# A change to a kernel

A Trainium2 kernel in Tile. Each change is traced through the code before it is run; then its result is given, and at the end why.

## The inputs

From the reference program:

~~~python
D_MODEL = 1024
BATCH = 1
SEQ = 2048
DEPTH = 1
DEC_BATCH = 1
DEC_SEQ = 1024
PAST_LEN = 128
CONV_WIDTH = 512
CONV_KERNEL = 31
N_HEADS = 4
HEAD_DIM = 64
V_DIM = 2 * HEAD_DIM
ATTN_WIDTH = N_HEADS * V_DIM
QK_WIDTH = N_HEADS * 2 * HEAD_DIM
ROPE_THETA = 10000.0
Q_BLOCK = 128
ALPHA = (2.0 * DEPTH) ** 0.25
BETA = (8.0 * DEPTH) ** -0.25
LN_EPS = 1e-5
SPLIT_SIZES = (CONV_WIDTH, CONV_WIDTH, CONV_WIDTH,
               QK_WIDTH, QK_WIDTH, ATTN_WIDTH,
               ATTN_WIDTH,
               D_MODEL, D_MODEL)
IN_WIDTH = sum(SPLIT_SIZES)
SPLIT_POINTS = tuple(int(v) for v in np.cumsum(SPLIT_SIZES)[:-1])
kernel_name = "hybrid_conformer_diffattn_encoder"
_first_inputs = setup_inputs
_narrow_inputs = setup_inputs
~~~

The reference program's inputs, by name, type and shape:

~~~text
x_prompt: float32 [1, 2048, 1024]
x_sample: float32 [1, 1024, 1024]
w_in: float32 [1, 1024, 5632]
b_in: float32 [1, 5632]
conv_dw: float32 [1, 31, 512]
conv_dw_b: float32 [1, 512]
conv_ln_g: float32 [1, 512]
conv_ln_b: float32 [1, 512]
w_conv_proj: float32 [1, 512, 1024]
b_conv_proj: float32 [1, 1024]
lam_q1: float32 [1, 64]
lam_k1: float32 [1, 64]
lam_q2: float32 [1, 64]
lam_k2: float32 [1, 64]
subln_g: float32 [1, 128]
w_attn_o: float32 [1, 512, 1024]
w_out: float32 [1, 1024, 1024]
b_out: float32 [1, 1024]
ln_g: float32 [1, 1024]
ln_b: float32 [1, 1024]
~~~

## The kernel

This version passes the check below. Parts that the changes do not touch are left out, as marked.

~~~python
import math
from collections import defaultdict
from contextlib import ExitStack
import numpy as np
import concourse.bass as bass
import concourse.tile as tile
from concourse import mybir
from concourse._compat import with_exitstack
F32 = mybir.dt.float32
F32R = mybir.dt.float32r
AF = mybir.ActivationFunctionType
ALU = mybir.AluOpType
PSUM = bass.MemoryType.PSUM
DRAM = bass.MemoryType.DRAM
P = 128
DM = 1024
KT = DM // P
CW = 512
CT = CW // P
TAPS = 31
HALO = (TAPS - 1) // 2
NH = 4
HD = 64
TB = 1024
LENS = (2048, 1024)
LAM_INIT = 0.8 - 0.6 * math.exp(-0.3 * 0)
ALPHA = 2.0 ** 0.25
EPS = 1e-5
SCALE = 1.0 / math.sqrt(HD)
KAPPA = 2.0 ** -11
LAGS = (8, 8)
NE = 8
CONV_N = TB + 16
NST = NH * sum(LENS) // P
ROOT_MAX = 1.8446742e19
GLU_A, GLU_B, CGATE, Q, K, V, AGATE, MCONV, MATTN = 0, 2, 4, 6, 8, 10, 12, 14, 18
@with_exitstack
def encoder_kernel(ctx: ExitStack, tc: tile.TileContext, t: dict):
    nc = tc.nc
    const = ctx.enter_context(tc.tile_pool(name="const", bufs=1))
    dram = ctx.enter_context(tc.tile_pool(name="dram", bufs=1, space=DRAM))
    cloads = []
    def cload(name, shape):
        cloads.append((const.tile(shape, F32, name=name), t[name]))
        return cloads[-1][0]
    bin_sb = cload("b_in_cols", [P, 44])
    dw_sb = cload("conv_dw", [P, CT, TAPS])
    cvec = cload("conv_vecs", [P, 3, CT])
# ... lines 49 to 51 left out
    ones_c = const.tile([P, P], F32R, name="ones_c")
    nc.vector.memset(ones_c.bitcast(F32), 1.0 / CW)
    ones1 = const.tile([P, 2], F32R, name="ones1")
    nc.vector.memset(ones1.bitcast(F32), 1.0)
    eps_t = const.tile([P, 1], F32, name="eps_t")
    nc.vector.memset(eps_t, EPS)
    zeros = const.tile([P, HALO], F32, name="zeros")
    nc.vector.memset(zeros, 0.0)
    qd, kd, vd, sd, sr, ud, cgd, agd, mcd, mad, ogd, ssqd, rrd = ([] for _ in range(13))
    for g, L in enumerate(LENS):
        qd.append([dram.tile([2, P, L], F32, name=f"qd{g}_{h}") for h in range(NH)])
        kd.append([dram.tile([2, P, L], F32, name=f"kd{g}_{h}") for h in range(NH)])
        vd.append(dram.tile([2, L // P, P, CW], F32, name=f"vd{g}"))
        sd.append([dram.tile([P, L], F32, name=f"sd{g}_{i}") for i in range(CT)])
        sr.append([dram.tile([P, L], F32, name=f"sr{g}_{i}") for i in range(CT)])
        ud.append([dram.tile([P, L + 2 * HALO], F32, name=f"ud{g}_{i}") for i in range(CT)])
        cgd.append([dram.tile([P, L], F32, name=f"cgd{g}_{i}") for i in range(CT)])
        agd.append([dram.tile([P, L], F32, name=f"agd{g}_{i}") for i in range(CT)])
        mcd.append([dram.tile([P, L], F32, name=f"mcd{g}_{i}") for i in range(KT)])
        mad.append([dram.tile([P, L], F32, name=f"mad{g}_{i}") for i in range(KT)])
        ssqd.append(dram.tile([NH * L // P, P], F32, name=f"ssqd{g}"))
        rrd.append(dram.tile([NH, L], F32, name=f"rrd{g}"))
        ogd.append([dram.tile([P, L], F32, name=f"ogd{g}_{i}") for i in range(NH)])
    def split(pool, tag, src, shape, bufs, lo_engine=None):
        hi = pool.tile(shape, F32R, name=tag + "h", bufs=bufs)
        lo = pool.tile(shape, F32R, name=tag + "l", bufs=bufs)
        nc.scalar.activation(hi, src, AF.Copy)
        (lo_engine or nc.vector).tensor_sub(lo, src, hi.bitcast(F32))
        return hi, lo
    def mm3(ps, a, b, first, last):
        (ah, al), (bh, bl) = a, b
        nc.tensor.matmul(ps, ah, bh, start=first, stop=False)
        nc.tensor.matmul(ps, al, bh, start=False, stop=False)
        nc.tensor.matmul(ps, ah, bl, start=False, stop=last)
    with ExitStack() as st:
        pool = lambda **k: st.enter_context(tc.tile_pool(reuse_waits="tile", **k))
# ... lines 88 to 91 left out
        cv = pool(name="a_cv", bufs=1)
# ... lines 93 to 95 left out
        tick, at = [0], defaultdict(list)
        def later(n, f):
            at[tick[0] + n].append(f)
        def begin_tick():
            for f in at.pop(tick[0], ()):
                f()
        def end_tick(taps):
            pump(taps)
            tick[0] += 1
        def load_raw(src, parts=1):
            raw = ld.tile([P, TB], F32, name="raw")
            for c in halves(parts):
                nc.sync.dma_start(raw[:, c], src[:, c] if parts > 1 else src)
            return raw
        def halves(parts):
            return [slice(i * TB // parts, (i + 1) * TB // parts) for i in range(parts)]
        def w_tiles():
            return [wp.tile([P, KT, 256], F32R, name=n) for n in ("wh", "wl")]
        def split_w(w, k0, k1, raw):
            hi, lo = (x[:, k0:k1] for x in w)
            raw = raw.rearrange("p (k f) -> p k f", f=256)
            nc.scalar.activation(hi, raw, AF.Copy)
            nc.gpsimd.tensor_sub(lo, raw, hi.bitcast(F32))
        class Weights:
            def __init__(self, c):
                self.raw = [load_raw(t["w_in"][c, :, i:i + 4]) for i in (0, 4)]
                self.w = None
            def split(self, i):
                if self.w is None:
                    self.w = w_tiles()
                split_w(self.w, 4 * i, 4 * i + 4, self.raw[i])
        def conv_unit(g, c, t0, t1):
            n = t1 - t0
            u = cv.tile([P, CONV_N + 2 * HALO], F32, name="uc", bufs=2)[:, :n + 2 * HALO]
            nc.sync.dma_start(u, ud[g][c][:, t0:t1 + 2 * HALO])
            acc = cv.tile([P, CONV_N], F32, name="acc", bufs=2)[:, :n]
            yield
            for k in range(TAPS):
                src = u[:, k:k + n]
                if k == 0:
                    nc.vector.tensor_scalar(acc, src, dw_sb[:, c, 0:1], cvec[:, 0, c:c + 1], op0=ALU.mult, op1=ALU.add)
                else:
                    nc.vector.scalar_tensor_tensor(acc, src, dw_sb[:, c, k:k + 1], acc, op0=ALU.mult, op1=ALU.add)
                yield
            nc.sync.dma_start(sr[g][c][:, t0:t1], acc)
        def norm(g, n):
            r = slice(n * 512, (n + 1) * 512)
            xs = [cv.tile([P, 512], F32, name="lx", bufs=CT) for _ in range(CT)]
            for c in range(CT):
                nc.sync.dma_start(xs[c], sr[g][c][:, r])
            tmp = lambda: cv.tile([P, 512], F32, name="lt", bufs=2)
            def sum4(parts):
                a, b = tmp(), tmp()
                nc.gpsimd.tensor_add(a, parts[0], parts[1])
                nc.gpsimd.tensor_add(b, parts[2], parts[3])
                nc.gpsimd.tensor_add(a, a, b)
                return split(cv, "lm", a, [P, 512], 1, nc.gpsimd)
            def mean(parts):
                m = psB.tile([P, 512], F32, name="psB")
                for i, part in enumerate(parts):
                    nc.tensor.matmul(m, ones_c, part, start=i == 0, stop=i == 1)
                return m
            yield 3
            parts = sum4(xs)
            yield 3
            m = mean(parts)
            yield 1
            sq = []
            for x in xs:
                nc.vector.tensor_sub(x, x, m)
                sq.append(cv.tile([P, 512], F32, name="lq", bufs=CT))
                nc.scalar.activation(sq[-1], x, AF.Square)
            yield 1
            parts = sum4(sq)
            yield 3
            m = mean(parts)
            yield 1
            rs = tmp()
            nc.scalar.activation(rs, m, AF.Sqrt, bias=eps_t)
            nc.vector.reciprocal(rs, rs)
            yield 1
            sg = [cv.tile([P, 512], F32, name="lq", bufs=CT) for _ in xs]
            for c, x in enumerate(xs):
                nc.vector.tensor_mul(x, x, rs)
                nc.scalar.activation(sg[c], x, AF.Sigmoid, bias=cvec[:, 2, c:c + 1], scale=cvec[:, 1, c:c + 1])
            yield 1
            for c, x in enumerate(xs):
                nc.vector.tensor_scalar(x, x, cvec[:, 1, c:c + 1], cvec[:, 2, c:c + 1], op0=ALU.mult, op1=ALU.add)
                nc.gpsimd.tensor_mul(x, x, sg[c])
                nc.sync.dma_start(sd[g][c][:, r], x)
            yield 2
        convs, norms = [], []
        def run_norms(it=None):
            if it is None:
                if not norms:
                    return
                it = norm(*norms.pop(0))
            n = next(it, None)
            if n is None:
                normer[0] = False
                start_norm()
            else:
                later(n, lambda: run_norms(it))
        normer = [False]
        def start_norm():
            if norms and not normer[0]:
                normer[0] = True
                later(1, run_norms)
        def pump(n):
            while n and convs:
                g, c, t0, t1, it = convs[0]
                if next(it, "end") == "end":
                    convs.pop(0)
                    if c == CT - 1:
                        done[g] = t1
                        while (normed[g] + 1) * 512 <= t1:
                            norms.append((g, normed[g]))
                            normed[g] += 1
                        start_norm()
                else:
                    n -= 1
        done, normed = [0, 0], [0, 0]
        order = [GLU_B, GLU_A, GLU_B + 1, GLU_A + 1, K, CGATE, K + 1, CGATE + 1, Q, AGATE, Q + 1, AGATE + 1, V, V + 1]
        order += list(range(MCONV, MCONV + 4)) + list(range(MATTN, MATTN + 4))
        def etile():
            return ev.tile([P, TB], F32, name="ev")
        class Block:
            def __init__(self, bi):
                self.bi, (self.g, self.b) = bi, blocks[bi]
                self.xs, self.glub = [], {}
                g, L, p0 = self.g, LENS[self.g], self.b * TB
                self.cos, self.sin = (cv.tile([P, TB], F32, name=n) for n in ("cos", "sin"))
                nc.sync.dma_start(self.cos, t["cos"][:, p0:p0 + TB])
                nc.sync.dma_start(self.sin, t["sin"][:, p0:p0 + TB])
                if self.b == 0:
                    for c in range(CT):
                        nc.sync.dma_start(ud[g][c][:, 0:HALO], zeros)
                        nc.sync.dma_start(ud[g][c][:, HALO + L:], zeros)
        def evac(B, c, j, ps):
            g, f, t0 = B.g, 2 * c + j, B.b * TB
            bias = bin_sb[:, f:f + 1]
            if c in (GLU_B, GLU_B + 1):
                B.glub[j] = s = etile()
                nc.scalar.activation(s, ps, AF.Sigmoid, bias=bias)
            elif c in (GLU_A, GLU_A + 1):
                s = B.glub[j]
                nc.vector.scalar_tensor_tensor(s, ps, bias, s, op0=ALU.add, op1=ALU.mult)
                nc.sync.dma_start(ud[g][2 * (c - GLU_A) + j][:, HALO + t0:HALO + t0 + TB], s)
            elif c in (CGATE, CGATE + 1, AGATE, AGATE + 1):
                s = etile()
                nc.scalar.activation(s, ps, AF.Sigmoid, bias=bias)
                nc.vector.scalar_tensor_tensor(s, ps, bias, s, op0=ALU.add, op1=ALU.mult)
                dst, i = (cgd, 2 * (c - CGATE) + j) if c < AGATE else (agd, 2 * (c - AGATE) + j)
                nc.sync.dma_start(dst[g][i][:, t0:t0 + TB], s)
            elif c >= MCONV:
                s = evm.tile([P, TB], F32, name="evm")
                nc.scalar.activation(s, ps, AF.Sigmoid, bias=bias)
                dst, i = (mcd, 2 * (c - MCONV) + j) if c < MATTN else (mad, 2 * (c - MATTN) + j)
                nc.sync.dma_start(dst[g][i][:, t0:t0 + TB], s)
            else:
                h = 2 * (c - (Q if c < K else K)) + j
                q, sw, qc = etile(), etile(), etile()
                nc.scalar.activation(q, ps, AF.Identity, bias=bias)
                nc.vector.scalar_tensor_tensor(qc, ps, bias, B.cos, op0=ALU.add, op1=ALU.mult)
                for a in range(4):
                    d = a ^ 1
                    nc.sync.dma_start(sw[d * 32:(d + 1) * 32], q[a * 32:(a + 1) * 32])
                def rotate():
                    nc.gpsimd.tensor_mul(sw, sw, B.sin)
                    nc.gpsimd.tensor_add(qc, qc, sw)
                def finish():
                    nc.scalar.activation(sw.bitcast(F32R), qc, AF.Copy)
                    nc.vector.tensor_sub(qc, qc, sw)
                    dst = qd if c < K else kd
                    nc.sync.dma_start(dst[g][h][0, :, t0:t0 + TB], sw)
                    nc.sync.dma_start(dst[g][h][1, :, t0:t0 + TB], qc)
                later(1, rotate)
                later(3, finish)
        def evac_v(B, c, t4, ps):
            o = (c - V) * 256
            vt, vh = etile(), etile()
            vt4, vh4 = (x.rearrange("p (t e) -> p t e", e=256) for x in (vt, vh))
            for i in range(4):
                nc.vector.tensor_add(vt4[:, i], ps[:, i * 256:(i + 1) * 256], bv[:, o:o + 256])
            def finish():
                nc.scalar.activation(vh.bitcast(F32R), vt, AF.Copy)
                nc.vector.tensor_sub(vt, vt, vh)
                for i, x in enumerate((vh4, vt4)):
                    r = B.b * 8 + t4 * 4
                    nc.sync.dma_start(vd[B.g][i, r:r + 4, :, o:o + 256].rearrange("t p e -> p t e"), x)
            later(1, finish)
        def load_x(raw, parts=1):
            hi = xp.tile([P, TB], F32R, name="xh")
            lo = xp.tile([P, TB], F32R, name="xl")
            for c in halves(parts):
                nc.scalar.activation(hi[:, c], raw[:, c], AF.Copy)
                nc.vector.tensor_sub(lo[:, c], raw[:, c], hi.bitcast(F32)[:, c])
            return hi, lo
        def mm(B, ps, w, j, k):
            for a, x in ((0, 0), (0, 1), (1, 0)):
                for n in range(2):
                    nc.tensor.matmul(ps[:, n * 512:(n + 1) * 512], w[a][:, k, j * P:(j + 1) * P],
                                     B.xs[k][x][:, n * 512:(n + 1) * 512],
                                     start=k == 0 and a == 0 and x == 0, stop=k == KT - 1 and a == 1)
        blocks = [(0, 0), (0, 1), (1, 0)]
        seq = [(bi, c) for bi in range(len(blocks)) for c in order]
        warm = cv.tile([P, 1], F32, name="warm")
        bv = cv.tile([P, CW], F32, name="bv")
        neglam, lscale, kscale, thr, epsl, gsub = (const.tile([P, 1], F32, name=n) for n in
                                                   ("neglam", "lscale", "kscale", "thr", "epsl", "gsub"))
        def lambdas():
            lprod = cv.tile([P, 2, HD], F32, name="lprod")
            nc.vector.tensor_mul(lprod, lamv[:, 0:4:2, :], lamv[:, 1:4:2, :])
            lsum = const.tile([P, 2], F32, name="lsum")
            nc.vector.reduce_sum(lsum, lprod, axis=mybir.AxisListType.X)
            nc.vector.tensor_scalar_min(lsum, lsum, 85.0)
            lexp = const.tile([P, 2], F32, name="lexp")
# ... lines 313 to 325 left out
            nc.vector.tensor_scalar_mul(gsub, subg, 1.0 - LAM_INIT)
        eng = mybir.EngineType
        with tc.manual_schedule(engines={eng.PE, eng.DVE, eng.Activation, eng.Pool}):
            nc.scalar.activation(warm, eps_t, AF.Sigmoid)
            ws, xs = [w_tiles()], []
            with tc.manual_schedule(engines={eng.SP}):
                for k in range(KT):
                    if k % 4 == 0:
                        raw = ld.tile([P, TB], F32, name="raw")
                    part = raw[:, k % 4 * 256:(k % 4 + 1) * 256]
                    nc.sync.dma_start(part, t["w_in"][order[0], :, k])
                    split_w(ws[0], k, k + 1, part)
                    parts = 1 if k else 2
                    xs.append(load_x(load_raw(t["xT"][0, :, k, :], parts), parts))
                nxt_w = Weights(order[1])
                B = Block(0)
# ... lines 342 to 344 left out
            lamv = cv.tile([P, 4, HD], F32, name="lam")
            nc.scalar.dma_start(lamv, bass.AP(tensor=t["lam"].tensor, offset=t["lam"].offset, ap=[[0, P], [HD, 4], [1, HD]]))
            nc.sync.dma_start(bv, bass.AP(tensor=t["b_v"].tensor, offset=t["b_v"].offset, ap=[[0, P], [1, CW]]))
            later(5, lambdas)
            for si, (bi, c) in enumerate(seq):
                w = ws.pop(0)
                last, first = c == order[-1], c == order[0]
                rate = (2, 2, 3)[bi]
                coming = nxt_w
                def prepare_w(i):
                    global_next = si + 2
                    if coming is not None:
                        coming.split(i)
                        if i == 1:
                            ws.append(coming.w)
                            return Weights(seq[global_next][1]) if global_next < len(seq) else None
                    return None
                made = [None]
                def step(i):
                    begin_tick()
                    if i < 2:
                        made[0] = prepare_w(i)
                if c in (V, V + 1):
                    for t4 in range(TB // P // 4):
                        ps = psA.tile([P, TB], F32, name="psA")
# ... lines 370 to 379 left out
                elif last or first:
                    nxt = []
                    raws = [load_raw(t["xT"][bi + 1, :, k, :]) for k in range(2)] if last and bi + 1 < len(blocks) else []
                    def next_x():
                        k = len(nxt)
                        nxt.append(load_x(raws[k]))
                        if k + 2 < KT:
                            raws.append(load_raw(t["xT"][bi + 1, :, k + 2, :]))
                    pss = [psA.tile([P, TB], F32, name="psA") for _ in range(2)]
                    for i in range(4):
                        step(i)
                        if raws:
                            for _ in range(1 if i == 0 else 2):
                                next_x()
                        for k in (2 * i, 2 * i + 1):
# ... lines 395 to 399 left out
                        end_tick(0 if raws else rate)
                    if raws:
                        next_x()
                        B = Block(bi + 1)
                        B.xs = nxt
                else:
                    for j in range(2):
                        ps = psA.tile([P, TB], F32, name="psA")
# ... lines 408 to 415 left out
                if c == GLU_A + 1:
                    t0, t1 = {(0, 0): (0, TB - 16), (0, 1): (TB - 16, 2 * TB), (1, 0): (0, TB)}[B.g, B.b]
                    convs += [(B.g, i, t0, t1, conv_unit(B.g, i, t0, t1)) for i in range(CT)]
            while at or convs or norms:
                begin_tick()
                end_tick(3)
    stats = const.tile([P, NST], F32, name="stats")
    col0 = [h * LENS[0] // P for h in range(NH)], [NH * LENS[0] // P + h * LENS[1] // P for h in range(NH)]
    def factors(g, pool, ps):
        n = NH * LENS[g] // P
        s0, s1, f = (pool.tile([NH * 16, P], F32, name=x, bufs=1)[:n] for x in ("ssq", "rs0", "fac"))
        nc.sync.dma_start(s0, ssqd[g])
        nc.tensor.transpose(ps[:n, :P], stats[:, col0[g][0]:col0[g][0] + n], ident)
        nc.vector.reciprocal(s1, ps[:n, :P])
        for _ in range(2):
            nc.vector.scalar_tensor_tensor(s0, s1, 1.0 / KAPPA, s0, op0=ALU.mult, op1=ALU.mult)
        nc.vector.tensor_scalar(f, s0, 1.0 / P, epsl[:n], op0=ALU.mult, op1=ALU.add)
        nc.vector.reciprocal(f, f)
        nc.vector.tensor_scalar(s0, s0, thr[:n], lscale[:n], op0=ALU.is_le, op1=ALU.mult)
        nc.vector.tensor_mul(s1, s1, s0)
        nc.scalar.activation(f, f, AF.Sqrt)
        nc.vector.tensor_mul(f, f, s1)
        nc.sync.dma_start(rrd[g].rearrange("h (t q) -> (h t) q", q=P), f)
    class Rows:
        def __init__(self, g, b):
            self.g, self.b, self.t0 = g, b, b * 512
            self.ins, self.gates, self.m, self.x, self.st = {"u": [], "o": []}, [], [], [], []
    def prepare(R, kind):
        g, r = R.g, slice(R.t0, R.t0 + 512)
        dst = R.ins[kind]
        loaded = []
        for i in range(CT + 2):
# ... lines 448 to 455 left out
            if i < CT:
# ... lines 457 to 459 left out
                loaded.append([cin.tile([P, 512], F32, name=n, bufs=2) for n in ("x1", "x2", "rb")[:len(src)]])
# ... lines 461 to 465 left out
    cw = ctx.enter_context(tc.tile_pool(name="c_w", bufs=1, reuse_waits="tile"))
    wres = {n: [cw.tile([P, CT, DM], F32R, name=n + x) for x in "hl"] for n in ("w_conv_proj", "w_attn_o")}
    with ExitStack() as st:
        pool = lambda **k: st.enter_context(tc.tile_pool(reuse_waits="tile", **k))
# ... lines 470 to 474 left out
        kvp = kv_stack.enter_context(tc.tile_pool(name="b_kv", bufs=2, side="right", reuse_waits="tile"))
# ... lines 476 to 478 left out
        class Head:
            def __init__(self, g, h):
                self.km, self.vv = {}, {}
                for hf in range(LENS[g] // 1024):
                    r = slice(hf * 1024, (hf + 1) * 1024)
                    for c in range(2):
                        self.km[c, hf] = kk = kvp.tile([P, 1024], F32R, name="km", bufs=6)
                        for i in range(2):
                            nc.sync.dma_start(kk.bitcast(F32)[i * HD:(i + 1) * HD], kd[g][h][i, c * HD:(c + 1) * HD, r])
                for hf in range(LENS[g] // 1024):
                    for i in range(2):
                        self.vv[hf, i] = vx = vp.tile([P, 8, P], F32R, name="vv")
                        nc.sync.dma_start(vx.bitcast(F32), vd[g][i, hf * 8:hf * 8 + 8, :, h * P:(h + 1) * P]
                                          .rearrange("t p e -> p t e"))
        class Pair:
            def __init__(self, g, h, qp):
                self.g, self.h, self.qp, self.L = g, h, qp, LENS[g]
                self.steps, self.lag = self.L // 256, LAGS[g]
                self.at, self.e, self.mx = 10 ** 6, {}, {}
                self.col = col0[g][h] + 2 * qp
            def load(self, head):
                self.km, self.vv = head.km, head.vv
                self.qt = []
                for c in range(2):
                    for i in range(2):
                        qq = kvp.tile([P, 256], F32R, name=f"qq{c}{i}", bufs=2)
                        for r in range(2):
                            nc.sync.dma_start(qq.bitcast(F32)[r * HD:(r + 1) * HD, :],
                                              qd[self.g][self.h][i, c * HD:(c + 1) * HD, self.qp * 256:self.qp * 256 + 256])
                        self.qt.append(qq)
        def score(p, j, c, hf):
            if hf == 0:
                if c == 0 or p.L == 2048:
                    p.tile = ep.tile([P, 2048], F32, name="e")
                p.e[j, c] = p.tile[:, c * p.L % 2048:][:, :p.L]
                p.mx[j, c] = sm.tile([P, 2], F32, name="mx")
            mx = p.mx[j, c]
            s = psS.tile([P, 1024], F32, name="s")
# ... lines 517 to 523 left out
        def soften(p, j, c):
            nh = p.L // 1024
            e = p.e[j, c]
            if c == 0:
                sc = stats[:, p.col + j:p.col + j + 1]
            else:
                sc = sm.tile([P, 1], F32, name="ssum")
            nc.scalar.activation(e, e, AF.Exp, bias=p.mx[j, c][:, nh - 1:nh], scale=-1.0, accum_out=sc)
            return sc
        def combine(p, j, sc):
            e, e0 = p.e[j, 1], p.e[j, 0]
            cc = sm.tile([P, 1], F32, name="cc")
            nc.vector.reciprocal(cc, sc)
            nc.gpsimd.tensor_mul(cc, cc, stats[:, p.col + j:p.col + j + 1])
            nc.gpsimd.tensor_scalar(e, e, cc, neglam, op0=ALU.mult, op1=ALU.mult)
            nc.gpsimd.tensor_add(e0, e0, e)
        def turn(p, kg):
            tp = psT.tile([P, 512], F32, name="tp").rearrange("p (a b) -> p a b", a=2)
            for i in range(2):
                for j in range(2):
                    kt = kg * 2 + i
                    nc.tensor.transpose(tp[:, i, j * P:(j + 1) * P], p.e[j, 0][:, kt * P:(kt + 1) * P], ident)
            ah = ap_.tile([P, 2, 256], F32R, name="ah")
            nc.scalar.activation(ah, tp, AF.Copy)
            return tp, ah
        def rest(tp, ah):
            al = ap_.tile([P, 2, 256], F32R, name="al")
            nc.vector.tensor_sub(al, tp, ah.bitcast(F32))
            return al
        def product(p, kg, ah, al):
            if kg == 0:
                p.ops = psO.tile([P, 512], F32, name="ops")
            for i in range(2):
                kt = kg * 2 + i
                mm3(p.ops[:, :256], (p.vv[kt // 8, 0][:, kt % 8], p.vv[kt // 8, 1][:, kt % 8]), (ah[:, i], al[:, i]), kt == 0, kt == p.L // P - 1)
        def squares(p):
            ot = sm.tile([P, 256], F32, name="ot", bufs=1)
            nc.scalar.activation(ot, p.ops[:, :256], AF.Copy)
            nc.sync.dma_start(ogd[p.g][p.h][:, p.qp * 256:p.qp * 256 + 256], ot)
            yield
            sq = sm.tile([P, 256], F32, name="sq", bufs=1)
            nc.scalar.activation(sq, ot, AF.Square, scale=kscale)
            yield
            p.sq = split(sm, "sq", sq, [P, 256], 1, nc.gpsimd)
            yield
        def sums(p, ps):
            row = sm.tile([1, 256], F32, name="row", bufs=1)
            for i in range(2):
                nc.tensor.matmul(ps.ops[0:1, 256:512], ones1[:, :1], p.sq[i], start=i == 0, stop=i == 1)
            nc.scalar.activation(row, ps.ops[0:1, 256:512], AF.Copy)
            c = p.col - col0[p.g][0]
            nc.sync.dma_start(ssqd[p.g][c:c + 2].rearrange("a b -> (a b)").unsqueeze(0), row)
            if p is pairs[NH * LENS[0] // 256 - 1]:
                late[now + 4].append(lambda: factors(0, sm, psT.tile([P, 512], F32, name="tp")))
        def resident():
            for n, (hi, lo) in wres.items():
                for k in range(CT):
                    for c in (slice(i, i + 256) for i in range(0, DM, 256)):
                        raw = sm.tile([P, 256], F32, name="wraw", bufs=1)
                        nc.sync.dma_start(raw, t[n][:, k, c])
                        yield
                        nc.scalar.activation(hi[:, k, c], raw, AF.Copy)
                        nc.gpsimd.tensor_sub(lo[:, k, c], raw, hi[:, k, c].bitcast(F32))
# ... lines 587 to 591 left out
        eng = mybir.EngineType
        with tc.manual_schedule(engines={eng.PE, eng.DVE, eng.Activation, eng.Pool}):
# ... lines 594 to 599 left out
            while todo or ready or before or mid or late:
# ... lines 601 to 617 left out
                        def f(p=p, j=j, c=c, now=now):
                            sc = soften(p, j, c)
                            if c == 1:
                                def f():
                                    combine(p, j, sc)
                                    live[0] -= p.L == 2048
                                late[now + 2].append(f)
# ... lines 625 to 653 left out
                if not todo and cin is None:
                    kv_stack.close()
                    cin = cin_stack.enter_context(tc.tile_pool(name="c_in", bufs=2, side="right", reuse_waits="tile"))
# ... lines 657 to 661 left out
    with ExitStack() as st:
        pool = lambda **k: st.enter_context(tc.tile_pool(reuse_waits="tile", **k))
# ... lines 664 to 668 left out
        def bload(name):
            s = bp.tile([P, DM], F32, name=name + "_b")
            nc.sync.dma_start(s, bass.AP(tensor=t[name].tensor, offset=t[name].offset, ap=[[0, P], [1, DM]]))
            return s
        def load_gates(R, f):
            r = slice(R.t0, R.t0 + 512)
            R.gates.append([io.tile([P, 512], F32, name=n, bufs=3) for n in ("mc", "ma")])
            for x, d in zip(R.gates[-1], (mcd, mad)):
                nc.sync.dma_start(x, d[R.g][f][:, r])
        def merge(R, meanwhile):
            for f in range(KT):
# ... lines 680 to 682 left out
                for n, src in (("w_conv_proj", R.ins["u"]), ("w_attn_o", R.ins["o"])):
                    y.append(psY.tile([P, 512], F32, name="y"))
# ... lines 685 to 695 left out
        def load_residual(R, tt):
            r0 = (0 if R.g == 0 else LENS[0]) + R.t0 + tt * P
            R.x.append(io.tile([P, DM], F32, name="xr", bufs=4))
            nc.sync.dma_start(R.x[tt], t["x"][r0:r0 + P, :])
        def residual(R, tt):
            nc.vector.scalar_tensor_tensor(R.x[tt], R.x[tt], ALPHA, bo, op0=ALU.mult, op1=ALU.add)
            R.st.append(io.tile([P, 2, 6], F32, name="bst", bufs=4))
        def finish(R, tt, parts=1):
            x, mv = R.x[tt], io.tile([P, 4], F32, name="mv", bufs=4)
            nc.vector.bn_aggr(mv[:, 0:2], R.st[tt])
            nc.vector.scalar_tensor_tensor(x, x, mv[:, 0:1], lg, op0=ALU.subtract, op1=ALU.mult)
            nc.scalar.activation(mv[:, 2:3], mv[:, 1:2], AF.Sqrt, bias=eps_t)
            nc.vector.reciprocal(mv[:, 3:4], mv[:, 2:3])
            for i in range(parts):
                c = slice(i * DM // parts, (i + 1) * DM // parts)
                nc.vector.scalar_tensor_tensor(x[:, c], x[:, c], mv[:, 3:4], lb[:, c], op0=ALU.mult, op1=ALU.add)
                nc.sync.dma_start(t["y"][R.g][R.t0 + tt * P:R.t0 + (tt + 1) * P, c], x[:, c])
        def add(R, n, tt, z):
            c = slice(n * 512, (n + 1) * 512)
            nc.vector.tensor_add(R.x[tt][:, c], R.x[tt][:, c], z)
            nc.vector.bn_stats(R.st[tt][:, n], R.x[tt][:, c])
        def w_piece(n, k, pool, tag, bufs, raw="zraw"):
            raw = cin.tile([P, 512], F32, name=raw, bufs=2)
            nc.sync.dma_start(raw, t["w_out"][:, k, n * 512:(n + 1) * 512])
            return split(pool, tag, raw, [P, 512], bufs, nc.gpsimd)
        order = [(n, k) for _ in rows for n in range(2) for k in range(KT)][:-KT]
        coming = []
        def next_piece():
            if order:
                coming.append(w_piece(*order.pop(0), io, "z", 3))
        def project(R, n, meanwhile):
            zs = [psZ.tile([P, 512], F32, name="z") for _ in range(4)]
            for k in range(KT):
                w = coming.pop(0)
                for tt in range(4):
                    mm3(zs[tt], [m[:, tt * P:(tt + 1) * P] for m in R.m[k]], w, k == 0, k == KT - 1)
                next_piece()
                for f in meanwhile[k:k + 1]:
                    f()
            for tt in range(4):
                add(R, n, tt, zs[tt])
        last = []
        def last_piece():
            k = len(last)
            last.append(w_piece(1, k, (cin, mp)[k // 4], "uo"[k // 4], 4, "x1"))
        def project_last(R):
            for tt in range(4):
                z = psZ.tile([P, 512], F32, name="z")
                for k in range(KT):
                    mm3(z, [m[:, tt * P:(tt + 1) * P] for m in R.m[k]], last[k], k == 0, k == KT - 1)
                add(R, 1, tt, z)
                finish(R, tt, 1 + tt // 3)
# ... lines 748 to 755 left out
        for R, nxt in zip(rows, rows[1:] + [None]):
            merge(R, meanwhile)
            if R is rows[0]:
                factors(1, io, psY.tile([P, 512], F32, name="y"))
# ... lines 760 to 770 left out
def _rope_tables():
    pos = np.arange(2048, dtype=np.float32)
    inv = (np.float32(1.0) / np.power(np.float32(10000.0), np.arange(0, HD, 2, dtype=np.float32) / np.float32(HD)))
    ang = (pos[None, :] * inv.astype(np.float32)[:, None]).astype(np.float32)
    c, s = np.cos(ang), np.sin(ang)
    cos = np.concatenate([c, c, c, c], axis=0)
    sin = np.concatenate([-s, s, -s, s], axis=0)
    return np.ascontiguousarray(cos, np.float32), np.ascontiguousarray(sin, np.float32)
def kernel(x_prompt, x_sample, w_in, b_in, conv_dw, conv_dw_b, conv_ln_g, conv_ln_b, w_conv_proj, b_conv_proj,
           lam_q1, lam_k1, lam_q2, lam_k2, subln_g, w_attn_o, w_out, b_out, ln_g, ln_b):
    import concourse.bacc as _bacc
    from concourse.bass_utils import run_bass_kernel_spmd as _run
    f = lambda a: np.ascontiguousarray(np.asarray(a))
    x = np.concatenate([f(x_prompt)[0], f(x_sample)[0]], axis=0)
    cos, sin = _rope_tables()
    cols = lambda v: v.reshape(-1, P).T
    host = {
        "xT": x.reshape(3, TB, KT, P).transpose(0, 3, 2, 1),
        "x": x,
        "w_in": f(w_in)[0].reshape(KT, P, 22, 256).transpose(2, 1, 0, 3),
        "b_in_cols": cols(f(b_in)[0]),
        "b_v": f(b_in)[0][2560:3072].reshape(1, CW),
        "conv_dw": f(conv_dw)[0].T.reshape(CT, P, TAPS).transpose(1, 0, 2),
        "conv_vecs": np.stack([cols(f(v)[0]) for v in (conv_dw_b, conv_ln_g, conv_ln_b)], axis=1),
        "w_conv_proj": f(w_conv_proj)[0].reshape(CT, P, DM).transpose(1, 0, 2),
        "b_conv_proj": cols(f(b_conv_proj)[0]),
        "lam": np.concatenate([f(lam_q1), f(lam_k1), f(lam_q2), f(lam_k2)], axis=0).reshape(1, 4, HD),
        "subln_g": f(subln_g)[0].reshape(P, 1),
        "w_attn_o": f(w_attn_o)[0].reshape(NH, P, DM).transpose(1, 0, 2),
        "w_out": f(w_out)[0].reshape(KT, P, DM).transpose(1, 0, 2),
        "b_out": f(b_out), "ln_g": f(ln_g), "ln_b": f(ln_b),
        "cos": cos, "sin": sin, "ident": np.eye(P, dtype=np.float32),
    }
    nc = _bacc.Bacc("TRN2", target_bir_lowering=False, num_devices=1, dynamic_dma_scratch_size=1024)
    arrays, t = {}, {}
    for name, a in host.items():
        a = np.ascontiguousarray(a)
        arrays["in_" + name] = a
        t[name] = nc.dram_tensor("in_" + name, a.shape, mybir.dt.from_np(a.dtype), kind="ExternalInput").ap()
    t["y"] = [nc.dram_tensor(f"out_{g}", (L, DM), F32, kind="ExternalOutput").ap() for g, L in enumerate(LENS)]
    with tile.TileContext(nc, schedule_with_timeline_sim=True) as tc:
        encoder_kernel(tc, t)
    r = _run(nc, [arrays], core_ids=[0])
    return tuple(r.results[0][f"out_{g}"].reshape(1, L, DM) for g, L in enumerate(LENS))
~~~

## The check

Each version is built for the chip and then run in the instruction-level simulator with its race detector on. The run must end, and the outputs must be finite and agree with the reference within bounds. A version can fail by a data race, a semaphore race, a deadlock, NaN or inf, wrong values, a read of memory that it has not written, or a refusal by the build. The simulator fills memory that was never written with NaN and refuses most reads of bytes that still belong to an earlier tile. Tile gives a tile its slot at its first write; tiles of one tag take their slots in the order in which the code first writes them, while other ready work may be reordered; a deadlock over slots is found when the kernel is built.

## Change 1, to the kernel above

~~~diff
--- before.py
+++ after.py
@@ -72,6 +72,7 @@
         ssqd.append(dram.tile([NH * L // P, P], F32, name=f"ssqd{g}"))
         rrd.append(dram.tile([NH, L], F32, name=f"rrd{g}"))
         ogd.append([dram.tile([P, L], F32, name=f"ogd{g}_{i}") for i in range(NH)])
+    wld = [dram.tile([P, KT, 256], F32R, name=f"wld{c}") for c in range(22)]
     def split(pool, tag, src, shape, bufs, lo_engine=None):
         hi = pool.tile(shape, F32R, name=tag + "h", bufs=bufs)
         lo = pool.tile(shape, F32R, name=tag + "l", bufs=bufs)
@@ -111,33 +112,46 @@
             return [slice(i * TB // parts, (i + 1) * TB // parts) for i in range(parts)]
         def w_tiles():
             return [wp.tile([P, KT, 256], F32R, name=n) for n in ("wh", "wl")]
-        def split_w(w, k0, k1, raw):
+        def split_w(w, k0, k1, raw, low=True):
             hi, lo = (x[:, k0:k1] for x in w)
             raw = raw.rearrange("p (k f) -> p k f", f=256)
             nc.scalar.activation(hi, raw, AF.Copy)
-            nc.gpsimd.tensor_sub(lo, raw, hi.bitcast(F32))
+            if low:
+                nc.gpsimd.tensor_sub(lo, raw, hi.bitcast(F32))
         class Weights:
-            def __init__(self, c):
+            def __init__(self, c, kept):
+                self.c, self.kept = c, kept
                 self.raw = [load_raw(t["w_in"][c, :, i:i + 4]) for i in (0, 4)]
                 self.w = None
             def split(self, i):
                 if self.w is None:
                     self.w = w_tiles()
-                split_w(self.w, 4 * i, 4 * i + 4, self.raw[i])
-        def conv_unit(g, c, t0, t1):
-            n = t1 - t0
-            u = cv.tile([P, CONV_N + 2 * HALO], F32, name="uc", bufs=2)[:, :n + 2 * HALO]
-            nc.sync.dma_start(u, ud[g][c][:, t0:t1 + 2 * HALO])
-            acc = cv.tile([P, CONV_N], F32, name="acc", bufs=2)[:, :n]
-            yield
-            for k in range(TAPS):
-                src = u[:, k:k + n]
-                if k == 0:
-                    nc.vector.tensor_scalar(acc, src, dw_sb[:, c, 0:1], cvec[:, 0, c:c + 1], op0=ALU.mult, op1=ALU.add)
-                else:
-                    nc.vector.scalar_tensor_tensor(acc, src, dw_sb[:, c, k:k + 1], acc, op0=ALU.mult, op1=ALU.add)
-                yield
-            nc.sync.dma_start(sr[g][c][:, t0:t1], acc)
+                    if self.kept:
+                        nc.sync.dma_start(self.w[1], wld[self.c])
+                split_w(self.w, 4 * i, 4 * i + 4, self.raw[i], not self.kept)
+                if i == 1 and not self.kept:
+                    later(2, lambda: nc.sync.dma_start(wld[self.c], self.w[1]))
+        class Conv:
+            def __init__(self, g, c, t0, t1):
+                self.g, self.c, self.t0, self.t1, self.left, self.primed = g, c, t0, t1, TAPS, False
+                self.it = self.taps()
+            def prime(self):
+                self.primed = True
+                n = self.t1 - self.t0 + 2 * HALO
+                self.u = cv.tile([P, CONV_N + 2 * HALO], F32, name="uc", bufs=2)[:, :n]
+                nc.sync.dma_start(self.u, ud[self.g][self.c][:, self.t0:self.t0 + n])
+            def taps(self):
+                n, c = self.t1 - self.t0, self.c
+                self.acc = acc = cv.tile([P, CONV_N], F32, name="acc", bufs=2)[:, :n]
+                for k in range(TAPS):
+                    src = self.u[:, k:k + n]
+                    if k == 0:
+                        nc.vector.tensor_scalar(acc, src, dw_sb[:, c, 0:1], cvec[:, 0, c:c + 1], op0=ALU.mult, op1=ALU.add)
+                    else:
+                        nc.vector.scalar_tensor_tensor(acc, src, dw_sb[:, c, k:k + 1], acc, op0=ALU.mult, op1=ALU.add)
+                    yield
+            def store(self):
+                nc.sync.dma_start(sr[self.g][self.c][:, self.t0:self.t1], self.acc)
         def norm(g, n):
             r = slice(n * 512, (n + 1) * 512)
             xs = [cv.tile([P, 512], F32, name="lx", bufs=CT) for _ in range(CT)]
@@ -155,9 +169,9 @@
                 for i, part in enumerate(parts):
                     nc.tensor.matmul(m, ones_c, part, start=i == 0, stop=i == 1)
                 return m
-            yield 3
+            yield 2
             parts = sum4(xs)
-            yield 3
+            yield 2
             m = mean(parts)
             yield 1
             sq = []
@@ -167,7 +181,7 @@
                 nc.scalar.activation(sq[-1], x, AF.Square)
             yield 1
             parts = sum4(sq)
-            yield 3
+            yield 2
             m = mean(parts)
             yield 1
             rs = tmp()
@@ -182,7 +196,10 @@
             for c, x in enumerate(xs):
                 nc.vector.tensor_scalar(x, x, cvec[:, 1, c:c + 1], cvec[:, 2, c:c + 1], op0=ALU.mult, op1=ALU.add)
                 nc.gpsimd.tensor_mul(x, x, sg[c])
-                nc.sync.dma_start(sd[g][c][:, r], x)
+            def store():
+                for c, x in enumerate(xs):
+                    nc.sync.dma_start(sd[g][c][:, r], x)
+            later(2, store)
             yield 2
         convs, norms = [], []
         def run_norms(it=None):
@@ -201,22 +218,35 @@
             if norms and not normer[0]:
                 normer[0] = True
                 later(1, run_norms)
+        def finished(g, c, t1):
+            if c < CT - 1:
+                return
+            while (normed[g] + 1) * 512 <= t1:
+                norms.append((g, normed[g]))
+                normed[g] += 1
+            start_norm()
         def pump(n):
             while n and convs:
-                g, c, t0, t1, it = convs[0]
-                if next(it, "end") == "end":
+                u = convs[0]
+                if u.left == TAPS and not u.primed:
+                    u.prime()
+                    return
+                next(u.it)
+                u.left -= 1
+                n -= 1
+                if u.left == TAPS - 14 and len(convs) > 1:
+                    convs[1].prime()
+                if not u.left:
                     convs.pop(0)
-                    if c == CT - 1:
-                        done[g] = t1
-                        while (normed[g] + 1) * 512 <= t1:
-                            norms.append((g, normed[g]))
-                            normed[g] += 1
-                        start_norm()
-                else:
-                    n -= 1
-        done, normed = [0, 0], [0, 0]
-        order = [GLU_B, GLU_A, GLU_B + 1, GLU_A + 1, K, CGATE, K + 1, CGATE + 1, Q, AGATE, Q + 1, AGATE + 1, V, V + 1]
-        order += list(range(MCONV, MCONV + 4)) + list(range(MATTN, MATTN + 4))
+                    later(2, u.store)
+                    later(3, lambda u=u: finished(u.g, u.c, u.t1))
+        normed = [0, 0]
+        glu = [GLU_B, GLU_A, GLU_B + 1, GLU_A + 1]
+        others = [K, CGATE, K + 1, CGATE + 1, Q, AGATE, Q + 1, AGATE + 1, V, V + 1]
+        merges = [*range(MCONV, MCONV + 4), *range(MATTN, MATTN + 4)]
+        orders = [glu + others + merges] * 2 + [glu + merges + [K, CGATE, K + 1, CGATE + 1, Q, V, Q + 1, V + 1, AGATE, AGATE + 1]]
+        def taps_of(bi, c):
+            return 2 if bi == 0 or c in (K, K + 1, Q, Q + 1) else 4 if bi == 2 and c >= MCONV else 3
         def etile():
             return ev.tile([P, TB], F32, name="ev")
         class Block:
@@ -240,37 +270,38 @@
             elif c in (GLU_A, GLU_A + 1):
                 s = B.glub[j]
                 nc.vector.scalar_tensor_tensor(s, ps, bias, s, op0=ALU.add, op1=ALU.mult)
-                nc.sync.dma_start(ud[g][2 * (c - GLU_A) + j][:, HALO + t0:HALO + t0 + TB], s)
+                later(1, lambda: nc.sync.dma_start(ud[g][2 * (c - GLU_A) + j][:, HALO + t0:HALO + t0 + TB], s))
             elif c in (CGATE, CGATE + 1, AGATE, AGATE + 1):
                 s = etile()
                 nc.scalar.activation(s, ps, AF.Sigmoid, bias=bias)
                 nc.vector.scalar_tensor_tensor(s, ps, bias, s, op0=ALU.add, op1=ALU.mult)
                 dst, i = (cgd, 2 * (c - CGATE) + j) if c < AGATE else (agd, 2 * (c - AGATE) + j)
-                nc.sync.dma_start(dst[g][i][:, t0:t0 + TB], s)
+                later(1, lambda: nc.sync.dma_start(dst[g][i][:, t0:t0 + TB], s))
             elif c >= MCONV:
                 s = evm.tile([P, TB], F32, name="evm")
                 nc.scalar.activation(s, ps, AF.Sigmoid, bias=bias)
                 dst, i = (mcd, 2 * (c - MCONV) + j) if c < MATTN else (mad, 2 * (c - MATTN) + j)
-                nc.sync.dma_start(dst[g][i][:, t0:t0 + TB], s)
+                later(1, lambda: nc.sync.dma_start(dst[g][i][:, t0:t0 + TB], s))
             else:
                 h = 2 * (c - (Q if c < K else K)) + j
-                q, sw, qc = etile(), etile(), etile()
-                nc.scalar.activation(q, ps, AF.Identity, bias=bias)
+                sn, sw, qc = etile(), etile(), etile()
+                nc.vector.scalar_tensor_tensor(sn, ps, bias, B.sin, op0=ALU.add, op1=ALU.mult)
                 nc.vector.scalar_tensor_tensor(qc, ps, bias, B.cos, op0=ALU.add, op1=ALU.mult)
-                for a in range(4):
-                    d = a ^ 1
-                    nc.sync.dma_start(sw[d * 32:(d + 1) * 32], q[a * 32:(a + 1) * 32])
-                def rotate():
-                    nc.gpsimd.tensor_mul(sw, sw, B.sin)
-                    nc.gpsimd.tensor_add(qc, qc, sw)
+                def swap():
+                    for a in range(4):
+                        d = a ^ 1
+                        nc.sync.dma_start(sw[d * 32:(d + 1) * 32], sn[a * 32:(a + 1) * 32])
                 def finish():
                     nc.scalar.activation(sw.bitcast(F32R), qc, AF.Copy)
                     nc.vector.tensor_sub(qc, qc, sw)
+                def store():
                     dst = qd if c < K else kd
                     nc.sync.dma_start(dst[g][h][0, :, t0:t0 + TB], sw)
                     nc.sync.dma_start(dst[g][h][1, :, t0:t0 + TB], qc)
-                later(1, rotate)
+                later(1, swap)
+                later(2, lambda: nc.gpsimd.tensor_add(qc, qc, sw))
                 later(3, finish)
+                later(4, store)
         def evac_v(B, c, t4, ps):
             o = (c - V) * 256
             vt, vh = etile(), etile()
@@ -280,10 +311,12 @@
             def finish():
                 nc.scalar.activation(vh.bitcast(F32R), vt, AF.Copy)
                 nc.vector.tensor_sub(vt, vt, vh)
+            def store():
                 for i, x in enumerate((vh4, vt4)):
                     r = B.b * 8 + t4 * 4
                     nc.sync.dma_start(vd[B.g][i, r:r + 4, :, o:o + 256].rearrange("t p e -> p t e"), x)
             later(1, finish)
+            later(2, store)
         def load_x(raw, parts=1):
             hi = xp.tile([P, TB], F32R, name="xh")
             lo = xp.tile([P, TB], F32R, name="xl")
@@ -298,7 +331,7 @@
                                      B.xs[k][x][:, n * 512:(n + 1) * 512],
                                      start=k == 0 and a == 0 and x == 0, stop=k == KT - 1 and a == 1)
         blocks = [(0, 0), (0, 1), (1, 0)]
-        seq = [(bi, c) for bi in range(len(blocks)) for c in order]
+        seq = [(bi, c) for bi in range(len(blocks)) for c in orders[bi]]
         warm = cv.tile([P, 1], F32, name="warm")
         bv = cv.tile([P, CW], F32, name="bv")
         neglam, lscale, kscale, thr, epsl, gsub = (const.tile([P, 1], F32, name=n) for n in
@@ -325,7 +358,7 @@
             nc.vector.tensor_scalar_max(epsl, epsl, 1e-35)
             nc.vector.tensor_scalar_mul(gsub, subg, 1.0 - LAM_INIT)
         eng = mybir.EngineType
-        with tc.manual_schedule(engines={eng.PE, eng.DVE, eng.Activation, eng.Pool}):
+        with tc.manual_schedule(engines={eng.PE, eng.DVE, eng.Activation, eng.Pool, eng.SP}):
             nc.scalar.activation(warm, eps_t, AF.Sigmoid)
             ws, xs = [w_tiles()], []
             with tc.manual_schedule(engines={eng.SP}):
@@ -333,11 +366,11 @@
                     if k % 4 == 0:
                         raw = ld.tile([P, TB], F32, name="raw")
                     part = raw[:, k % 4 * 256:(k % 4 + 1) * 256]
-                    nc.sync.dma_start(part, t["w_in"][order[0], :, k])
+                    nc.sync.dma_start(part, t["w_in"][seq[0][1], :, k])
                     split_w(ws[0], k, k + 1, part)
                     parts = 1 if k else 2
                     xs.append(load_x(load_raw(t["xT"][0, :, k, :], parts), parts))
-                nxt_w = Weights(order[1])
+                nxt_w = Weights(seq[1][1], False)
                 B = Block(0)
                 B.xs = xs
             for x, src in cloads:
@@ -346,10 +379,16 @@
             nc.scalar.dma_start(lamv, bass.AP(tensor=t["lam"].tensor, offset=t["lam"].offset, ap=[[0, P], [HD, 4], [1, HD]]))
             nc.sync.dma_start(bv, bass.AP(tensor=t["b_v"].tensor, offset=t["b_v"].offset, ap=[[0, P], [1, CW]]))
             later(5, lambdas)
+            raws = []
+            def load_next_x():
+                raws.append(etile())
+                nc.sync.dma_start(raws[-1], t["xT"][bi + 1, :, len(raws) - 1, :])
             for si, (bi, c) in enumerate(seq):
                 w = ws.pop(0)
-                last, first = c == order[-1], c == order[0]
-                rate = (2, 2, 3)[bi]
+                pos = orders[bi].index(c)
+                left, first = len(orders[bi]) - 1 - pos if bi + 1 < len(blocks) else 99, pos == 0
+                last = left == 0
+                rate = taps_of(bi, c)
                 coming = nxt_w
                 def prepare_w(i):
                     global_next = si + 2
@@ -357,13 +396,15 @@
                         coming.split(i)
                         if i == 1:
                             ws.append(coming.w)
-                            return Weights(seq[global_next][1]) if global_next < len(seq) else None
+                            return Weights(seq[global_next][1], seq[global_next][0] > 0) if global_next < len(seq) else None
                     return None
                 made = [None]
                 def step(i):
                     begin_tick()
                     if i < 2:
                         made[0] = prepare_w(i)
+                    if left in (1, 2) and len(raws) < 7:
+                        load_next_x()
                 if c in (V, V + 1):
                     for t4 in range(TB // P // 4):
                         ps = psA.tile([P, TB], F32, name="psA")
@@ -379,16 +420,14 @@
                             end_tick(rate)
                 elif last or first:
                     nxt = []
-                    raws = [load_raw(t["xT"][bi + 1, :, k, :]) for k in range(2)] if last and bi + 1 < len(blocks) else []
                     def next_x():
-                        k = len(nxt)
-                        nxt.append(load_x(raws[k]))
-                        if k + 2 < KT:
-                            raws.append(load_raw(t["xT"][bi + 1, :, k + 2, :]))
+                        nxt.append(load_x(raws[len(nxt)]))
+                        if len(raws) < KT:
+                            load_next_x()
                     pss = [psA.tile([P, TB], F32, name="psA") for _ in range(2)]
                     for i in range(4):
                         step(i)
-                        if raws:
+                        if last:
                             for _ in range(1 if i == 0 else 2):
                                 next_x()
                         for k in (2 * i, 2 * i + 1):
@@ -397,9 +436,10 @@
                         if i == 3:
                             for j in range(2):
                                 later(1, lambda B=B, c=c, j=j, ps=pss[j]: evac(B, c, j, ps))
-                        end_tick(0 if raws else rate)
-                    if raws:
+                        end_tick(1 if last else rate)
+                    if last:
                         next_x()
+                        raws.clear()
                         B = Block(bi + 1)
                         B.xs = nxt
                 else:
@@ -413,12 +453,13 @@
                                 later(1, lambda B=B, c=c, j=j, ps=ps: evac(B, c, j, ps))
                             end_tick(rate)
                 nxt_w = made[0] if made[0] is not None else None
-                if c == GLU_A + 1:
+                if c in (GLU_A, GLU_A + 1):
                     t0, t1 = {(0, 0): (0, TB - 16), (0, 1): (TB - 16, 2 * TB), (1, 0): (0, TB)}[B.g, B.b]
-                    convs += [(B.g, i, t0, t1, conv_unit(B.g, i, t0, t1)) for i in range(CT)]
+                    units = [Conv(B.g, i, t0, t1) for i in ((0, 1) if c == GLU_A else (2, 3))]
+                    later(2, lambda units=units: convs.extend(units))
             while at or convs or norms:
                 begin_tick()
-                end_tick(3)
+                end_tick(4)
     stats = const.tile([P, NST], F32, name="stats")
     col0 = [h * LENS[0] // P for h in range(NH)], [NH * LENS[0] // P + h * LENS[1] // P for h in range(NH)]
     def factors(g, pool, ps):
@@ -774,7 +815,7 @@
     ang = (pos[None, :] * inv.astype(np.float32)[:, None]).astype(np.float32)
     c, s = np.cos(ang), np.sin(ang)
     cos = np.concatenate([c, c, c, c], axis=0)
-    sin = np.concatenate([-s, s, -s, s], axis=0)
+    sin = np.concatenate([s, -s, s, -s], axis=0)
     return np.ascontiguousarray(cos, np.float32), np.ascontiguousarray(sin, np.float32)
 def kernel(x_prompt, x_sample, w_in, b_in, conv_dw, conv_dw_b, conv_ln_g, conv_ln_b, w_conv_proj, b_conv_proj,
            lam_q1, lam_k1, lam_q2, lam_k2, subln_g, w_attn_o, w_out, b_out, ln_g, ln_b):
~~~

### Trace

1. The diff in order:
- `wld`: 22 DRAM tiles `[P, KT, 256]`, dtype F32R.
- `split_w` gains `low`. `Weights` gains `kept`, a reload `wld -> self.w[1]` and a delayed store `self.w[1] -> wld` (tag `wl`).
- `conv_unit` becomes `Conv` (`uc`, `acc`, 2 slots each), with `prime`, `taps` and `store`.
- `norm` has shorter yields and a delayed `sd` store.
- `pump`, `finished`, `orders` and `taps_of` are new scheduling.
- `evac` has delayed stores, and its rotation multiplies by sin before the swap (tag `ev`). `evac_v` has a delayed store.
- SP joins `manual_schedule`.
- `raws` moves from `ld` to `ev`, and its loads start two chunks early.
- `convs` is extended at both GLU_A chunks. The drain rate is 4.
- The host `sin` signs flip.

2. Rotation. Before, quarter `d = a ^ 1` of `sw` received `q[a]` and was multiplied by `sin[d]`, with sin = [-s, s, -s, s]. Now `sn[a] = (ps+bias)*sin'[a]` moves to quarter `d`, so sin'[a] must equal the old sin[a^1], which is [s, -s, s, -s]. The host line gives `[s, -s, s, -s]`. For a=0, s·q0 lands in quarter 1, and the old code put s·q0 there. Equal. Each vector instruction has one PSUM input (`ps`); `B.sin` is in SBUF. Legal.

3. Order of the rotation. With evac at tick T, the swap is at T+1, the add at T+2, `finish` at T+3 and the store at T+4. Each is traced after its producer, so the read of `sw` is tracked against the four DMAs. The closures capture locals of one `evac` call, so a later call does not rebind `s`, `dst` or `i`.

4. Conv units. Does `prime` read `ud` before it is written? Take T as the last tick of GLU_A. Evac runs at T+1 and its `later(1, ...)` DMA at T+2. The `later(2, ... convs.extend(units))` call comes after `end_tick`, when the tick is already T+1, so it fires at T+3. The prime in `pump` follows. The store is traced first.

5. `pump` trips. On the first trip `left` is 31 and the unit is unprimed, so it primes and returns. The next trips take taps 0, 1 and so on. At `left == 17` (14 taps done) `convs[1].prime()` takes the second `uc` slot. Unit 2 is primed at unit 1's tap 14, when unit 0 has had all 31 taps, so two slots serve. The 31st `next` yields after k=30 and `StopIteration` is never raised. The `acc` store runs two ticks later and `finished` three ticks later, so `norm` reads `sr` after the traced store.

6. `raws` counts. If each chunk calls `step` four times, left=2 gives 4 loads and left=1 gives 3 more, 7 in all. In the last chunk i=0 consumes one and loads the eighth; i=1..3 consume two each, reaching 7; the final `next_x()` makes 8. Index 7 is the largest. `raws.clear()` follows. For bi=2 `left` starts at 99 and reaches neither 1 nor 2 nor 0, since it is 99 throughout, so `bi + 1` is never 3. The bufs of `ev` are on a left-out line, so whether seven or eight live tiles fit cannot be settled here.

7. `wld` stores, traced from the start. `nxt_w = Weights(seq[1][1], False)` is for GLU_A = 2. At si=0, tick 0 runs `coming.split(0)` and tick 1 runs `coming.split(1)`. The latter calls `later(2, lambda: nc.sync.dma_start(wld[self.c], self.w[1]))`, so tick 3 issues a DMA on the SP queue. Its source is `self.w[1]`, made by `wp.tile([P, KT, 256], F32R, name="wl")`. Its destination is `dram.tile([P, KT, 256], F32R, ...)`. Shapes match.

8. Is that dtype pair legal on `nc.sync`? Equal names suggest a plain copy. The Trainium skill's page "DMA: Bandwidth & Descriptors" says a DMA reads a float32r source as float32, so a float32r destination is always a cast. It says casting is available only on the GpSimd path and that this is enforced at build time. Neither side is bitcast here, so the destination remains F32R and the source counts as F32. This is a cast on an SP DMA, which the build refuses.

9. Does other code issue an SP DMA with an F32R destination? `kk.bitcast(F32)`, `vx.bitcast(F32)` and `qq.bitcast(F32)` all present F32 destinations to F32 DRAM. `sw.bitcast(F32R)` is an activation output, and its later DMA uses plain `sw`. So the passing printed code never exercised this pair and does not contradict the rule. The reload `nc.sync.dma_start(self.w[1], wld[self.c])` has the same F32R destination and meets the same rule.

10. Who writes each `wld[c]` before its reload? `Weights` objects with `kept` False cover `seq[1]` to `seq[21]`, that is, every chunk of block 0 except GLU_B = 0. Chunk 0 uses `split_w(ws[0], k, k + 1, part)` directly, and no added line stores `ws[0][1]` to `wld[0]`. At si=20, `global_next` is 22, `seq[22] = (1, 0)` and `kept` is True. Its `split(0)` at si=21 reads `wld[0]`, which nothing wrote, and `low` is False, so no subtraction fills `lo`. This is a certain read of unwritten DRAM for block 1, if the kernel is ever run.

11. Middle case of the reuse. For c=2 the low half is stored at tick 3 and reloaded in block 1, and `hi` is recomputed from the same `w_in`, so the pair is consistent. Only index 0 lacks a writer.

12. SP in program order. The stores are delayed so that a wait for data does not hold later loads. The pool sizes of `wp`, `ld` and `ev` are left out, so a slot cycle can be neither shown nor excluded. Any such cycle is found when the traced program is scheduled, which is after instruction construction at tick 3.

13. Norm. `store` is a nested function over the local `xs`, called at +2 while the generator's last `yield 2` also resumes at +2. `store` was registered first, so it is traced before the next norm's `lx` tiles are written. Closed by `later(2, store)` standing before `yield 2`.

14. Ranking. Two faults hold on every schedule: the F32R-destination DMA on SP, met while the program is built, and the missing writer of `wld[0]`, met only in a run. The first stops the second from being reached. The forecast is a refusal by the build at the first `wld` store. If that pair were accepted, the read of unwritten `wld[0]` would fail next.

Verdict before the run: the build refuses it (chance of passing: 3 in 100).

### Result

The version was refused by the build.

~~~text
ValueError: only gpsimd can initiate dmas that cast (dtypes that differ, or float32r to float32r), but attempted to cast in_=AP(tensor=Tile(name='wl_343', shape=VecI64([128, 8, 256]), dtype=dt.float32r, base_partition=0, manual_sbuf_range=None, manual_base_name=None, donated_from=None), offset=0, ap=[[2048, 128], [256, 8], [1, 256]], const_val=None, runtime_checks=(), dep_tracking_offset=None) to out=AP(tensor=Tile(name='wld0_176', shape=VecI64([128, 8, 256]), dtype=dt.float32r, base_partition=0, manual_sbuf_range=None, manual_base_name=None, donated_from=None), offset=0, ap=[[2048, 128], [256, 8], [1, 256]], const_val=None, runtime_checks=(), dep_tracking_offset=None)
  line 429, in encoder_kernel: step(i)
  line 403, in step: begin_tick()
  line 102, in begin_tick: f()
  line 133, in <lambda>: later(2, lambda: nc.sync.dma_start(wld[self.c], self.w[1]))
~~~

## Trying a fix

Step 8 found it: in `wl_343` to `wld0_176` both sides are float32r. Step 9's reload needs the same F32 view. Step 10's gap is real but misnumbered: `GLU_B` is 2 and `GLU_A` is 0, so `wld[2]`, not `wld[0]`, lacks its writer; store it too.

~~~diff
--- before.py
+++ after.py
@@ -73,5 +73,5 @@
         rrd.append(dram.tile([NH, L], F32, name=f"rrd{g}"))
         ogd.append([dram.tile([P, L], F32, name=f"ogd{g}_{i}") for i in range(NH)])
-    wld = [dram.tile([P, KT, 256], F32R, name=f"wld{c}") for c in range(22)]
+    wld = [dram.tile([P, KT, 256], F32, name=f"wld{c}") for c in range(22)]
     def split(pool, tag, src, shape, bufs, lo_engine=None):
         hi = pool.tile(shape, F32R, name=tag + "h", bufs=bufs)
@@ -128,8 +128,8 @@
                     self.w = w_tiles()
                     if self.kept:
-                        nc.sync.dma_start(self.w[1], wld[self.c])
+                        nc.sync.dma_start(self.w[1].bitcast(F32), wld[self.c])
                 split_w(self.w, 4 * i, 4 * i + 4, self.raw[i], not self.kept)
                 if i == 1 and not self.kept:
-                    later(2, lambda: nc.sync.dma_start(wld[self.c], self.w[1]))
+                    later(2, lambda: nc.sync.dma_start(wld[self.c], self.w[1].bitcast(F32)))
         class Conv:
             def __init__(self, g, c, t0, t1):
@@ -380,4 +380,5 @@
             nc.sync.dma_start(bv, bass.AP(tensor=t["b_v"].tensor, offset=t["b_v"].offset, ap=[[0, P], [1, CW]]))
             later(5, lambdas)
+            later(2, lambda w=ws[0]: nc.sync.dma_start(wld[seq[0][1]], w[1].bitcast(F32)))
             raws = []
             def load_next_x():
~~~

Both DMAs become F32 to F32 copies of the same bytes, as `vx.bitcast(F32)` already does, and every `wld` entry gains a writer in block 0. The added store is traced at tick 2, before the first `wl` slot can be wanted again, and its default argument keeps the pair after `ws.pop(0)`. The slots of `ev`, set on a left-out line, and the new order on SP remain the main risk; a pass is likelier than not. Chance of passing: 77 in 100.

The patched version passed the check.

The pass confirms that the F32 views remove the refusal and that the spill, the reload and the added store agree with the reference; the patched version was not run on a chip. The patch cures the fault and gives up nothing of the change. The hunks ran together, so no run tested the store to `wld[2]` alone. The slots of `ev` and the order on SP raised no fault.

## Why change 1 failed

The message and the Trainium skill's page "DMA: Bandwidth & Descriptors" give the rule: a copy into a float32r destination is a cast, and only the GpSimd queue may start one. Before the change the low half stayed in SBUF, so no DMA carried it.

The second rule, by the code: a reload needs an earlier store of the same index. The subtraction used to write every low half.

On a chip. The build refuses this version, so no program exists and nothing reaches a chip.

The trace in hindsight. Step 8 decided it; step 7 had the right copy and the right tick, 3.

False: step 7, "for GLU_A = 2". The constants give `GLU_A` = 0 and `GLU_B` = 2. Step 10, "GLU_B = 0", "`seq[22] = (1, 0)`" and "reads `wld[0]`": `seq[22]` is (1, 2), and `wld[2]` lacks a writer. Step 11, "For c=2 the low half is stored at tick 3" and "Only index 0 lacks a writer": c = 0 is stored then, and index 2 lacks one. Step 14 repeats "the missing writer of `wld[0]`".

The second fault is real in the code, but no run met it. The patched version lacks it, because its added `later(2, ...)` line stores `wld[seq[0][1]]`.

Steps 6 and 12 left pool sizes open on left-out lines. The refusal settles neither; the patched version's pass shows that the slots suffice there.

To carry over. When a DMA is issued from any queue but GpSimd's, check that its destination is not float32r and that the two dtypes agree; otherwise issue the copy from GpSimd or, for a spill and its reload as here, view the float32r side as float32. When a change spills data and reloads it, check that every index reloaded has an earlier store, including that of a first chunk that bypasses the common class. Look up the constants before naming that index.
